# A change to a kernel

A Trainium2 kernel in Tile. Each change is traced through the code before it is run; then its result is given, and at the end why.

## The inputs

From the reference program:

~~~python
D_MODEL = 2048
BATCH = 1
SEQ = 512
DEPTH = 1
CTX_LEN = 256
GRID_W = 64
D_MIX = D_MODEL
S5_WIDTH = D_MIX // 2
S5_GROUP = 16
S5_GROUPS = S5_WIDTH // S5_GROUP
S5_STATE = 64
DN_WIDTH = D_MIX - S5_WIDTH
DN_HEAD_DIM = 128
DN_HEADS = DN_WIDTH // DN_HEAD_DIM
DN_CONV = 5
DN_CHUNK = 64
N_IN = S5_WIDTH + 4 * DN_WIDTH + 4 * DN_HEADS
N_EXPERTS = 16
EXPERT_FF = D_MODEL // 2
EC_CAPACITY_FACTOR = 2
DEEPNORM_ALPHA = (2 * DEPTH) ** 0.25
DEEPNORM_BETA = (8 * DEPTH) ** -0.25
LN_EPS = 1e-5
RMS_EPS = 1e-6
kernel_name = "hybrid_s5_gdn_ec_dit_trunk"
_first_inputs = setup_inputs
_narrow_inputs = setup_inputs
~~~

The reference program's inputs, by name, type and shape:

~~~text
x: float32 [1, 512, 2048]
c: float32 [1, 2048]
ctx: float32 [1, 256, 2048]
c_ctx: float32 [2048]
ada_w: float32 [1, 2048, 12288]
ada_b: float32 [1, 12288]
w_in: float32 [1, 2048, 5152]
w_out: float32 [1, 2048, 2048]
s5_lam_re: float32 [1, 2, 64, 64]
s5_lam_im: float32 [1, 2, 64, 64]
s5_log_step: float32 [1, 2, 64]
s5_b_re: float32 [1, 2, 64, 64, 16]
s5_b_im: float32 [1, 2, 64, 64, 16]
s5_c_re: float32 [1, 2, 64, 16, 64]
s5_c_im: float32 [1, 2, 64, 16, 64]
s5_d: float32 [1, 1024]
s5_glu_w: float32 [1, 1024, 1024]
s5_glu_b: float32 [1, 1024]
dn_conv_w: float32 [1, 5, 3072]
dn_a_log: float32 [1, 2, 8]
dn_dt_bias: float32 [1, 2, 8]
dn_norm_w: float32 [1, 128]
ln1_g: float32 [1, 2048]
ln1_b: float32 [1, 2048]
ln2_g: float32 [1, 2048]
ln2_b: float32 [1, 2048]
router_w: float32 [1, 2048, 16]
exp_w1: float32 [1, 16, 2048, 1024]
exp_w3: float32 [1, 16, 2048, 1024]
exp_w2: float32 [1, 16, 1024, 2048]
~~~

## The kernel

This version passes the check below. Parts that the changes do not touch are left out, as marked.

~~~python
import itertools, math
PR=[12, 12, 5, 10, 3]
from contextlib import ExitStack
import numpy as np
import concourse.bass as bass
import concourse.tile as tile
from concourse import mybir
from concourse.masks import make_identity
F32 = mybir.dt.float32
F32R = mybir.dt.float32r
I32 = mybir.dt.int32
AF = mybir.ActivationFunctionType
# ... lines 13 to 16 left out
MUL, ADD, SUB = ALU.mult, ALU.add, ALU.subtract
D = 2048
# ... lines 19 to 22 left out
KT = D // 128
# ... lines 24 to 26 left out
ALPHA = 2.0 ** 0.25
# ... lines 28 to 31 left out
def ap(t, off, dims):
    return bass.AP(tensor=t.tensor, offset=t.offset + off, ap=[list(d) for d in dims])
def bc(a, shape):
    return a.to_broadcast(shape)
def mp(K, shape=(128, 4, 128), tag="mp"):
    return K.ps.tile(list(shape), F32, name=tag, tag=tag, bufs=K.banks[tag])
def pp(K, n=512):
    t = K.ps.tile([128, 512], F32, name="pp", tag="pp", bufs=K.banks["pp"])
    return t[:, :n]
def rsqrt(K, pool, y, x, shape, tag="rs"):
    V = K.nc.vector
    b = pool.tile(shape, I32, name=tag + "b")
    t = pool.tile(shape, F32, name=tag + "t")
    V.tensor_single_scalar(b, x.bitcast(I32), 1, op=ALU.arith_shift_right)
# ... lines 46 to 48 left out
        V.tensor_tensor(t, y, y, op=MUL)
        V.tensor_tensor(t, t, x, op=MUL)
        V.scalar_tensor_tensor(y, t, 1.5, y, op0=ADD, op1=MUL)
def exp_acc(K, pool, y, x, shape, tag="xa"):
    V = K.nc.vector
# ... lines 54 to 63 left out
    V.tensor_tensor(y, y, r, op=MUL)
    V.tensor_scalar(t, t, 127.0, 8388608.0, op0=ADD, op1=MUL)
# ... lines 66 to 68 left out
    V.scalar_tensor_tensor(y, y, 1.0, n.bitcast(F32), op0=ADD, op1=MUL)
    V.scalar_tensor_tensor(y, x, -87.3, y, op0=ALU.is_ge, op1=MUL)
def cmul(V, o, a, b, t):
    V.tensor_tensor(o[0], a[0], b[0], op=MUL)
    V.tensor_tensor(t, a[1], b[1], op=MUL)
    V.tensor_tensor(o[0], o[0], t, op=SUB)
    V.tensor_tensor(o[1], a[0], b[1], op=MUL)
    V.tensor_tensor(t, a[1], b[0], op=MUL)
    V.tensor_tensor(o[1], o[1], t, op=ADD)
def constants(K):
    nc = K.nc
    cp = K.const
    K.ident = cp.tile([128, 128], F32, name="ident")
    make_identity(nc, K.ident)
    with K.tc.tile_pool(name="ctmp", bufs=1) as tp:
# ... lines 84 to 86 left out
        K.sel32 = cp.tile([128, 32], F32, name="sel32")
        nc.vector.tensor_scalar(K.sel32, i2, 0.0, None, op0=ALU.is_equal)
        K.sel16 = K.sel32[:, 0:16]
# ... lines 90 to 92 left out
        K.eye16 = cp.tile([128, 16], F32, name="eye16")
        nc.vector.tensor_scalar(K.eye16, i16, 0.0, None, op0=ALU.is_equal)
# ... lines 95 to 97 left out
        K.par = cp.tile([128, 2], F32, name="par")
        nc.vector.tensor_scalar(K.par[:, 0:1], t, 0.0, None, op0=ALU.is_equal)
        nc.vector.tensor_scalar(K.par[:, 1:2], t, 16.0, None, op0=ALU.is_equal)
        K.i16 = cp.tile([96, 16, 16], F32, name="i16")
        g = tp.tile([96, 16, 16], I32, name="tg")
        nc.gpsimd.iota(g, pattern=[[1, 16], [-1, 16]], base=0, channel_multiplier=0)
        nc.vector.tensor_scalar(K.i16, g, 0.0, None, op0=ALU.is_equal)
    K.half = cp.tile([128, 2], F32, name="half")
    nc.gpsimd.memset(K.half, 0.0)
    nc.gpsimd.memset(K.half[0:64, 0:1], 1.0)
    nc.gpsimd.memset(K.half[64:128, 1:2], 1.0)
def cond_params(K, I, p0):
# ... lines 110 to 115 left out
    K.cT = K.const.tile([128, KT, 32], F32, name="cT", tag="cT")
# ... lines 117 to 119 left out
    nc.scalar.activation(th, pc, AF.Tanh, scale=0.5)
    nc.scalar.activation(xh, pc, AF.Copy, scale=0.5)
    nc.vector.scalar_tensor_tensor(K.cT[:, :, 0:2].rearrange("p k m -> p m k"), th, 1.0, xh, op0=ADD, op1=MUL)
def small_params(K, I, p0):
# ... lines 124 to 129 left out
    K.cols = K.const.tile([128, 128], F32, name="cols")
    nc.vector.tensor_copy(K.cols[:, 0:96], pc)
def more_params(K, I, p0):
# ... lines 133 to 137 left out
    for i, nm in enumerate(("ln1_g", "ln1_b")):
        nc.sync.dma_start(r2[9 + 16 * i:25 + 16 * i], I[nm].rearrange("(k p) -> k p", p=128))
    pc = mp(K, (128, 41))
    T.transpose(pc, r2, K.ident[:41, :41])
    nc.vector.tensor_copy(K.cols[:, 96:128], pc[:, 9:41])
    K.glub = K.const.tile([128, 8], F32, name="glub")
    nc.scalar.activation(K.glub, pc[:, 0:8], AF.Copy, scale=0.5)
    K.nw = K.const.tile([128, 1], F32, name="nw")
# ... lines 146 to 148 left out
    K.cw = K.const.tile([128, 5, 24], F32, name="cw")
# ... lines 150 to 152 left out
    K.gbias = K.const.tile([64, 1], F32, name="gbias")
    K.nega = K.const.tile([64, 1], F32, name="nega")
# ... lines 155 to 160 left out
    exp_acc(K, p0, K.nega, al, [64, 1], tag="na")
    nc.vector.tensor_scalar(K.nega, K.nega, -1.0, None, op0=MUL)
def ada_chunk(K, I, pool, c0, nk=8, bufs=2):
# ... lines 164 to 166 left out
    for k0 in range(0, KT, nk):
        aw = pool.tile([128, nk, 512], F32, name="aw", tag="aw", bufs=bufs)
        nc.sync.dma_start(aw, ap(src, c0 + k0 * 128 * 6 * D, [[6 * D, 128], [128 * 6 * D, nk], [1, 512]]))
# ... lines 170 to 181 left out
def ada_cols(K, I, pool, c0, dst, m, **kw):
# ... lines 183 to 187 left out
    nc.vector.tensor_tensor(dst, pm, bc(K.cols[:, cb:cb + 4][:, :, None], [128, 4, m]), op=ADD)
    yield from ()
def ada_vec(K, I, pool, c0, dst, m, nk, bufs):
    nc = K.nc
    V = nc.vector
    acc = pool.tile([128, 512], F32, name="part2", bufs=1)
    for k0 in range(0, KT, nk):
        aw = pool.tile([128, nk, 512], F32, name="aw", tag="aw", bufs=bufs)
        nc.sync.dma_start(aw, ap(I["ada_w"], c0 + k0 * 128 * 6 * D, [[6 * D, 128], [128 * 6 * D, nk], [1, 512]]))
        for kk in range(nk):
            c = K.cT[:, k0 + kk, 0:1]
            if k0 + kk == 0:
                V.tensor_scalar(acc, aw[:, kk], c, None, op0=MUL)
            else:
                V.scalar_tensor_tensor(acc, aw[:, kk], c, acc, op0=MUL, op1=ADD)
# ... lines 203 to 205 left out
    V.transpose(t, acc)
# ... lines 207 to 212 left out
    V.tensor_tensor(dst, pm, K.cols[:, cb:cb + 4][:, :, None], op=ADD)
def ada_pair(K, I, pool, c0, dst, n):
# ... lines 215 to 219 left out
    for k0 in range(0, KT, nk):
        aw = pool.tile([128, 512 * AWK[1]], F32, name="aw", bufs=AWB)[:, 0:2 * w * nk].rearrange("p (k s c) -> p k s c", k=nk, s=2)
        for s in range(2):
            nc.sync.dma_start(aw[:, :, s], ap(src, (1 - s) * D + c0 + k0 * 128 * 6 * D, [[6 * D, 128], [128 * 6 * D, nk], [1, w]]))
# ... lines 224 to 229 left out
    for s in range(2):
        cb = (1 - s) * KT + c0 // 128
        nc.vector.tensor_tensor(dst[:, s], pm[:, n * s:n * s + n], bc(K.cols[:, cb:cb + n][:, :, None], [128, n, 2]), op=ADD)
    nc.vector.tensor_scalar(dst[:, 0], dst[:, 0], 1.0, None, op0=ADD)
def phase_in(K, I, accp, keep):
    nc = K.nc
    T, V = nc.tensor, nc.vector
# ... lines 237 to 239 left out
    with K.tc.tile_pool(name="p0", bufs=1) as p0:
# ... lines 241 to 246 left out
        def columns(xt, k0, n, load):
            c0 = 128 * (k0 % 4)
            if load:
                for b in range(4):
                    nc.sync.dma_start(xt[:, b, c0:c0 + load], ap(I["x"], 16 * b * D + 128 * k0, [[D, 16], [64 * D, 8], [1, load]]))
                nc.sync.dma_start(xt[:, 4:6, c0:c0 + load], ap(I["ctx"], 128 * k0, [[D, 128], [128 * D, 2], [1, load]]))
# ... lines 253 to 263 left out
        for k0, n in steps:
# ... lines 265 to 304 left out
def add_to(V, acc, x, first):
    if first:
        V.tensor_copy(acc, x)
    else:
        V.tensor_tensor(acc, acc, x, op=ADD)
def split_w(K, src, off, pitch, nk, M=128, pool=None):
# ... lines 311 to 314 left out
    wr, wh, wl = (p.tile([128, full * 128], dt, name=nm, bufs=b)[:, :nk * M].rearrange("p (k m) -> p k m", k=nk)
                  for p, nm, dt, b in ((K.wx, "wrx", F32, 1) if K.wx and K.nsp % 3 == 2 else (wp, "wr", F32, wb[0]), (wp, "wh", F32R, wb[1]), (wp, "wl", F32R, wb[1])))
# ... lines 317 to 326 left out
    S.pl = pp(K)
    S.pc = pp(K, NC) if ctx else None
    for k0 in range(0, KT, K.wk):
# ... lines 330 to 337 left out
    S = Ctx()
# ... lines 339 to 344 left out
    S = Ctx()
# ... lines 346 to 372 left out
def gates(K, tp):
    nc = K.nc
    V, A = nc.vector, nc.scalar
    K.tm = K.gtp.tile([128, 6, 128], F32, name="tm")
# ... lines 377 to 381 left out
    for a, n in ((0, NL), (NL, NC)):
        gb = tp.tile([128, NL], F32, name="gb")[:, :n]
        nc.sync.dma_start(gb, K.pab[:, a:a + n])
        x, e, z, z2, q = (tp.tile([64, NL], F32, name=nm, tag=tag)[:, :n] for nm, tag in (("gx", "gx"), ("ge", "ge"), ("gz", "gz"), ("gz2", "gz2"), ("gq", "grh")))
# ... lines 386 to 388 left out
        A.activation(e, e, AF.Exp, scale=-1.0)
        V.tensor_scalar(z, e, 2.0, None, op0=ADD)
        V.reciprocal(z, z)
        V.tensor_tensor(z, z, e, op=MUL)
        V.tensor_tensor(z2, z, z, op=MUL)
# ... lines 394 to 396 left out
        V.scalar_tensor_tensor(q, q, 2.0, z, op0=ADD, op1=MUL)
        V.scalar_tensor_tensor(q, x, 0.0, q, op0=ALU.max, op1=ADD)
        V.tensor_scalar(q, q, K.nega, None, op0=MUL)
# ... lines 400 to 407 left out
    K.neg = K.gtp.tile([128, 6, 64], F32, name="neg")
    A.activation(K.neg, K.tm[:, :, 0:64], AF.Exp)
    V.tensor_scalar(K.neg, K.neg, -1.0, None, op0=MUL)
def conv_silu(K, col, parts, out, th, eng):
    nc = K.nc
    N = sum(n for _, _, n in parts)
    for p, a, n in parts:
        nc.scalar.activation(out[:, a:a + n], p, AF.Identity, scale=K.cw[:, 2, col:col + 1])
# ... lines 416 to 424 left out
    K.ZW = []
    for i in range(2):
        K.ZW.append((K.dn.tile([128, 12, 128], F32, name=f"zw{i}"), K.dn.tile([128, 6, 64], F32, name=f"xt{i}")))
    K.M32 = K.dn.tile([128, 12, 32], F32, name="m32")
# ... lines 429 to 434 left out
def dn_front(K, h, S):
    nc = K.nc
    dn, tm = K.dn, K.tm
    V, A, G, T = nc.vector, nc.scalar, nc.gpsimd, nc.tensor
# ... lines 439 to 444 left out
    be = [tm[:, :, 64 + 32 * d + h] for d in range(2)]
    S.kd = dn.tile([128, 2, 6], F32, name="kd", bufs=3)
    S.gl = dn.tile([128, 2, 6], F32, name="gl", bufs=3)
    dts = []
    for d in range(2):
# ... lines 450 to 459 left out
        G.affine_select(dt, dt, pattern=[[0, 6], [1, 128]], compare_op=ALU.is_ge, fill=-1e30, base=0, channel_multiplier=-1)
# ... lines 461 to 466 left out
    S.rn = rn = dn.tile([128, 10], F32, name="rn", bufs=3)
    S.kn = kn = dn.tile([128, 6, 128], F32, name="kn", bufs=3)
# ... lines 469 to 476 left out
    S.qT = qT = dn.tile([128, NL], F32, name="qT", bufs=2)
# ... lines 478 to 488 left out
    S.kT = kT = dn.tile([128, NT], F32, name="kT", bufs=1)
# ... lines 490 to 495 left out
    S.U = U = dn.tile([128, 12, 128], F32, name="U", bufs=2)
# ... lines 497 to 509 left out
    S.Ub = dn.tile([96, 16, 16], F32, name="Ub", tag="dO", bufs=2)
    nc.sync.dma_start(S.Ub, ap(us, 0, [[UP // 8, 96], [128, 16], [1, 16]]))
    S.qk = qk = dn.tile([128, 2, 4, 128], F32, name="qk", bufs=2)
    dq = qk[:, 1]
    G.tensor_tensor(dq, gb[:, 0:4], bc(gc[1][:, 0:4][:, :, None], [128, 4, 128]), op=SUB)
    G.affine_select(dq, dq, pattern=[[0, 4], [-1, 128]], compare_op=ALU.is_ge, fill=-1e30, base=0, channel_multiplier=1)
# ... lines 516 to 521 left out
    V.tensor_tensor(dq, pqk, dq, op=MUL)
# ... lines 523 to 533 left out
    S.qd = []
# ... lines 535 to 539 left out
    S.vt = vt = dn.tile([128, 6, 128], F32, name="vt", bufs=2)
# ... lines 541 to 549 left out
    V, A, T = nc.vector, nc.scalar, nc.tensor
# ... lines 551 to 568 left out
    for pr in range(2):
# ... lines 570 to 647 left out
    V, A, G, T = nc.vector, nc.scalar, nc.gpsimd, nc.tensor
# ... lines 649 to 652 left out
    S.po = po = mp(K, tag="po")
# ... lines 654 to 696 left out
def dn_finish(K, h, S):
    nc = K.nc
    dn = K.dn
    V, A, T = nc.vector, nc.scalar, nc.tensor
# ... lines 701 to 704 left out
    A.activation(zs, pz, AF.Copy, scale=0.5)
    A.activation(pz, pz, AF.Tanh, scale=0.5)
    V.scalar_tensor_tensor(zs, pz, 1.0, zs, op0=ADD, op1=MUL)
# ... lines 708 to 715 left out
    V.tensor_tensor(so, so, sc, op=MUL)
    V.tensor_tensor(so, so, sc, op=MUL)
    V.tensor_scalar(so, so, 1.0 / 128, 1e-6, op0=MUL, op1=ADD)
    rsqrt(K, dn, f, so, [128, 4], tag="ro")
    V.tensor_tensor(f, f, sc, op=MUL)
    on = S.qk[:, 0]
# ... lines 722 to 725 left out
    S.zs = zs
# ... lines 727 to 732 left out
def merge(*parts):
    live = [[g, n, 0] for g, n in parts]
    while live:
        e = min(live, key=lambda x: x[2] / x[1])
        e[2] += 1
        try:
            next(e[0])
# ... lines 740 to 780 left out
def s5_powers(K, I, keep, p):
    nc = K.nc
    V, A, T = nc.vector, nc.scalar, nc.tensor
    sh = [128, 64]
    lam = []
    for nm in ("s5_lam_re", "s5_lam_im"):
        s = p.tile([128, 2, 64], F32, name="lrow", tag="crow1")
        for j in range(2):
            nc.scalar.dma_start(s[:, j], I[nm].rearrange("d g p -> (d g) p"))
        pt = mp(K, (128, 2, 64))
        T.transpose(pt.rearrange("p a b -> p (a b)"), s.rearrange("p a b -> p (a b)"), K.ident)
        l = keep.tile([128, 64], F32, name="l" + nm)
# ... lines 793 to 796 left out
    lg = p.tile([128, 2, 64], F32, name="lg", tag="crow1")[:, 0]
    ls = p.tile(sh, F32, name="ls")
    st = p.tile(sh, F32, name="st")
    for d in range(2):
        nc.scalar.dma_start(lg[64 * d:64 * d + 64], ap(I["s5_log_step"], 64 * d, [[0, 64], [1, 64]]))
    A.copy(ls.rearrange("p (l j) -> p j l", j=4), lg.rearrange("p (j l) -> p j l", j=4))
# ... lines 803 to 805 left out
        V.tensor_tensor(a[i], lam[i], st, op=MUL)
# ... lines 807 to 837 left out
def s5_prep(K, I, base, p, lam, Pw):
    nc = K.nc
    V, A, T = nc.vector, nc.scalar, nc.tensor
# ... lines 841 to 867 left out
    V.tensor_tensor(den, lam[0], lam[0], op=MUL)
    V.tensor_tensor(t, lam[1], lam[1], op=MUL)
    V.tensor_tensor(den, den, t, op=ADD)
    V.reciprocal(den, den)
    co = [p.tile(sh, F32, name=f"co{i}") for i in range(2)]
    V.tensor_tensor(co[0], num, lam[0], op=MUL)
    V.tensor_tensor(t, Pw[1][:, 1], lam[1], op=MUL)
    V.tensor_tensor(co[0], co[0], t, op=ADD)
    V.tensor_tensor(co[1], Pw[1][:, 1], lam[0], op=MUL)
    V.tensor_tensor(t, num, lam[1], op=MUL)
    V.tensor_tensor(co[1], co[1], t, op=SUB)
    for i in range(2):
        V.tensor_tensor(co[i], co[i], den, op=MUL)
    bt = []
    for i, nm in enumerate(("s5_b_re", "s5_b_im")):
        s = p.tile([64, 2, 64, 16], F32, name="brow", bufs=1)
        nc.scalar.dma_start(s, I[nm].rearrange("d g p c -> g d (p c)"))
# ... lines 885 to 901 left out
    for i, nm in enumerate(("s5_c_re", "s5_c_im")):
        for k in range(8):
            s = p.tile([128, 2, 64], F32, name="crow", bufs=3)
            nc.scalar.dma_start(s, I[nm][:, 8 * k:8 * k + 8].rearrange("d g c p -> (g c) d p"))
# ... lines 906 to 909 left out
            A.activation(dst, pt, AF.Copy, scale=1.0 if i == 0 else -1.0)
    return pO, bb, cT
def s5_lags(K, sp, bt, pO, bb, cT):
    nc = K.nc
    V, A, T = nc.vector, nc.scalar, nc.tensor
# ... lines 915 to 919 left out
    for i in range(2):
# ... lines 921 to 923 left out
        for d in range(2):
            A.activation(Bz[:, :, :, :, d], b4, AF.Copy, scale=K.half[:, 1 - d:2 - d])
# ... lines 926 to 946 left out
    K.ds5 = sp.tile([128, 16], F32, name="ds5")
# ... lines 948 to 952 left out
        pr = bc(pw[:, :, 0, g:g + 4].rearrange("p j g -> p g j")[:, :, :, None], sh)
# ... lines 954 to 963 left out
    V, A, G, T = nc.vector, nc.scalar, nc.gpsimd, nc.tensor
# ... lines 965 to 1020 left out
    V, A, T = nc.vector, nc.scalar, nc.tensor
# ... lines 1022 to 1024 left out
        py = mp(K, (128, 4, 64))
# ... lines 1026 to 1040 left out
    K.nc.gpsimd.tensor_tensor(lo, src, hi.bitcast(F32), op=SUB)
# ... lines 1042 to 1050 left out
def s5_gelu(K, gp):
    nc = K.nc
    V, A = nc.vector, nc.scalar
    for i in UO:
# ... lines 1055 to 1057 left out
        V.tensor_tensor(t, y, y, op=MUL)
        V.tensor_scalar(t, t, 0.044715, 1.0, op0=MUL, op1=ADD)
        V.tensor_tensor(t, t, y, op=MUL)
        A.activation(t, t, AF.Tanh, scale=math.sqrt(2.0 / math.pi))
        V.tensor_scalar(t, t, 0.5, 0.5, op0=MUL, op1=ADD)
# ... lines 1063 to 1066 left out
def s5_glu(K, I, pool):
# ... lines 1068 to 1077 left out
    for m in range(8):
# ... lines 1079 to 1085 left out
        A.activation(t, pz, AF.Tanh, scale=0.5, bias=K.glub[:, m:m + 1])
# ... lines 1087 to 1091 left out
def mix_tiles(K, I, k0, n, hi, lo):
    c = max(1, 4 // n)
    for m0 in range(0, KT, c):
        wh, wl = split_w(K, I["w_out"], 128 * m0 + k0 * 128 * D, D, n, M=128 * c)
# ... lines 1096 to 1101 left out
def mix_parts(K, I, gp, parts):
    nc = K.nc
    V, A = nc.vector, nc.scalar
    for k0, n in parts:
# ... lines 1106 to 1109 left out
        for m, pz in mix_tiles(K, I, k0, n, hi, lo):
            y = K.Y[:, m]
            if k0 == 0:
                A.activation(y, pz, AF.Copy, scale=K.g1[:, m])
            else:
                V.scalar_tensor_tensor(y, pz, K.g1[:, m], y, op0=MUL, op1=ADD)
            if k0 == 4:
                x = gp.tile([128, NL], F32, name="opr", bufs=OPB)
                nc.sync.dma_start(x, K.xTd[:, m])
                V.scalar_tensor_tensor(y, x, ALPHA, y, op0=MUL, op1=ADD)
            yield
def ada_rest(K, I):
    nc = K.nc
    cols = [K.const.tile([128, KT, 1], F32, name=f"ada{s}") for s in range(2, 6)]
    K.g1, K.sh2, K.sc2, K.g2 = cols
    for s, dst in zip(range(2, 6), cols):
        for ch in range(4):
            f = ada_vec if 4 * (s - 2) + ch in AV else ada_cols
            yield from f(K, I, K.ada, s * D + ch * 512, dst[:, 4 * ch:4 * ch + 4], 1, nk=K.nka[0], bufs=K.nka[1])
# ... lines 1129 to 1131 left out
def router_prep(K, I, pool):
    nc = K.nc
    V, T = nc.vector, nc.tensor
    lg, lb = K.cols[:, 96:112], K.cols[:, 112:128]
    K.A = K.const.tile([128, KT], F32, name="colA")
    K.B = K.const.tile([128, KT], F32, name="colB")
    V.tensor_tensor(K.A, lg, K.sc2[:, :, 0], op=MUL)
    V.tensor_tensor(K.B, lb, K.sc2[:, :, 0], op=MUL)
# ... lines 1140 to 1159 left out
    for i, nm in enumerate(("ln2_g", "ln2_b")):
        nc.sync.dma_start(r2[16 * i:16 * i + 16], I[nm].rearrange("(k p) -> k p", p=128))
# ... lines 1162 to 1165 left out
def mixer_out(K, I, p3, gp):
# ... lines 1167 to 1171 left out
    for m, pz in mix_tiles(K, I, *PARTS[-1], *K.opz):
        t = gp.tile([128, NL], F32, name="opr", bufs=OPB) if m % 2 else p3.tile([128, NL], F32, name="yT", bufs=YB)
        ts.append(t)
        if m % MA[0] in MA[1]:
            A.activation(t, pz, AF.Copy, scale=K.g1[:, m])
# ... lines 1177 to 1198 left out
    nm = p3.tile([128, 4], F32, name="nmr")
    V.scalar_tensor_tensor(nm, K.mv[:, :, 0], -1.0, K.rstd, op0=MUL, op1=MUL)
    for b in range(4):
        A.activation(K.y[:, :, b], K.y[:, :, b], AF.Identity, scale=K.rstd[:, b:b + 1], bias=nm[:, b:b + 1])
# ... lines 1203 to 1215 left out
    V.tensor_tensor(l, pl, l, op=SUB)
    V.tensor_tensor(l, l, bc(K.rstd[:, :, None], sh), op=MUL)
    V.tensor_tensor(l, l, bc(K.sW[:, 1:2, :], sh), op=ADD)
    mx = p3.tile([128, 4], F32, name="lmx")
    V.tensor_reduce(mx, l, axis=AX.X, op=ALU.max)
    V.tensor_tensor(l, l, bc(mx[:, :, None], sh), op=SUB)
    e = p3.tile(sh, F32, name="lex")
    exp_acc(K, p3, e, l, sh)
    V.tensor_reduce(mx, e, axis=AX.X, op=ADD)
    V.reciprocal(mx, mx)
    V.tensor_tensor(K.aff, e, bc(mx[:, :, None], sh), op=MUL)
    pt = mp(K, (NE, 4, 128))
    for b in range(4):
        T.transpose(pt[:, b], K.aff[:, b], K.ident)
    w = p3.tile([NE, NL], F32, name="wk", tag="yT", bufs=3)
    V.tensor_copy(w.rearrange("e (r w) -> e w r", r=8), pt.rearrange("e b (w r) -> e (b w) r", r=8))
    m8 = p3.tile([NE, 8], F32, name="m8", bufs=2)
    for i in range(8):
        V.max(out=m8, in_=w)
        V.match_replace(out=w, in_to_replace=m8, in_values=w, imm_value=-1.0)
    s = p3.tile([NE, NL], F32, name="sl", tag="yT", bufs=3)
    c = p3.tile([NE, NL], F32, name="cu", tag="yT", bufs=3)
    sl = p3.tile([NE, NL], F32, name="slt", tag="yT", bufs=3)
    one = p3.tile([NE, 1], F32, name="one16")
    nc.gpsimd.memset(one, 1.0)
    V.tensor_scalar(s, w, 0.0, None, op0=ALU.is_lt)
    V.tensor_tensor_scan(c, bc(one, [NE, NL]), s, 0.0, op0=MUL, op1=ADD)
    V.tensor_tensor(c, c, s, op=MUL)
    V.tensor_scalar(sl.rearrange("e (w r) -> e r w", r=8), c.rearrange("e (r w) -> e r w", r=8), -1.0, None, op0=ADD)
    pt = mp(K, (128, 4, NE))
    for b in range(4):
        T.transpose(pt[:, b], sl[:, 128 * b:128 * b + 128], K.ident[:NE, :NE])
    V.tensor_copy(K.slot, pt)
def gather(K, pr, ep, S):
    nc = K.nc
    V, A, T = nc.vector, nc.scalar, nc.tensor
    oh = ep.tile([128, 4, 2, 64], F32, name="oh")
    for a in range(2):
        V.tensor_tensor(oh[:, :, a], bc(K.iota64[:, None, :], [128, 4, 64]), bc(K.slot[:, :, 2 * pr + a:2 * pr + a + 1], [128, 4, 64]), op=ALU.is_equal)
    S.oh = ohf = oh.rearrange("p b a s -> p b (a s)")
    S.selT = ep.tile([128, KT, 128], F32, name="selT")
    for q in range(4):
        pg = pp(K).rearrange("p (a b) -> p a b", a=4)
        for j in range(4):
            k = 4 * q + j
            for b in range(4):
                T.matmul(pg[:, j], K.y[:, k, b], ohf[:, b], start=(b == 0), stop=(b == 3))
        for j in range(4):
            k = 4 * q + j
            A.activation(S.selT[:, k], pg[:, j], AF.Identity, scale=K.A[:, k:k + 1], bias=K.B[:, k:k + 1])
        yield
def load(K, shape, src, gate=None, n=None):
    if gate is None and K.pre:
        return K.pre.pop(0)
    i, K.nw_ = K.nw_, K.nw_ + 1
    if 0 <= i - K.nws < NWX:
        t = K.wy.tile(shape, F32, name=f"wy{i}")
    else:
        t = K.ws.tile(shape, F32, name="ws", tag="ws", bufs=K.nws)
    if gate is not None:
        K.nc.gpsimd.tensor_copy(t[:, 0, 0:1], gate)
    t = t[:, :n]
    K.nc.sync.dma_start(t, src)
    return t
def load_in(K, I, pr, k0, w, a, gate=None):
    return load(K, [128, 2, FF], ap(I[("exp_w1", "exp_w3")[w]], (2 * pr + a) * D * FF + k0 * 128 * FF, [[FF, 128], [128 * FF, 2], [1, FF]]), gate)
def begin(K, I, gates):
    n = len(K.pre)
    for i, g in enumerate(gates, n):
        K.pre.append(load_in(K, I, 0, 2 * (i // 4), i // 2 % 2, i % 2, g))
def slots(K, pr, S):
    V, A, T = K.nc.vector, K.nc.scalar, K.nc.tensor
    S.G = K.ep2.tile([128, NL], F32R, name="G")
    pg = pp(K)
    for b in range(4):
        T.transpose(pg[:, 128 * b:128 * b + 128], S.oh[:, b], K.ident)
    A.copy(S.G, pg)
    pg = pp(K, 2)
    for b in range(4):
        T.matmul(pg, S.oh[:, b], K.aff[:, b, 2 * pr:2 * pr + 2], start=(b == 0), stop=(b == 3))
# ... lines 1296 to 1302 stand in the diff
        ws = {}
        for w in range(2):
# ... lines 1305 to 1310 stand in the diff
                    for a in range(2):
                        T.matmul(acc4[2 * w + c][64 * a:64 * a + 64], S.selT[:, k, 64 * a:64 * a + 64], ws[w, a][:, kk, 512 * c:512 * c + 512],
                                 start=(k == 0), stop=(k == KT - 1), tile_position=(0, 64 * a))
        if k0 + 2 < KT:
            fill(k0 // 2 + 1)
def hidden(K, S, fill):
    nc = K.nc
    V, A, T = nc.vector, nc.scalar, nc.tensor
    acc4 = S.acc4
    hid = K.ep2.tile([128, 2, 512], F32, name="hid", tag="row", bufs=2)
    for c in range(2):
        A.activation(hid[:, c], acc4[c], AF.Tanh, scale=0.5)
        V.scalar_tensor_tensor(hid[:, c], hid[:, c], 1.0, acc4[c], op0=ADD, op1=MUL)
        V.scalar_tensor_tensor(hid[:, c], hid[:, c], 0.5, acc4[2 + c], op0=MUL, op1=MUL)
    fill()
    S.hT = K.ep2.tile([128, 8, 128], F32, name="hT")
    for c in range(2):
        pt = pp(K).rearrange("p (a b) -> p a b", a=4)
        for j in range(4):
            T.transpose(pt[:, j], hid[:, c, 128 * j:128 * j + 128], K.ident)
        A.copy(S.hT[:, 4 * c:4 * c + 4], pt)
def load_out(K, I, pr, a, f, n, c0, w):
    return load(K, [128, n, w], ap(I["exp_w2"], (2 * pr + a) * D * FF + f * 128 * D + c0, [[D, 128], [128 * D, n], [1, w]]))
def expert_out(K, I, pr, S, fill):
    T = K.nc.tensor
    step = 0
    for h in range(2):
        acc = [mp(K, (128, 512)) for _ in range(2)]
        for f0 in range(0, 8, 2):
            ws = [load_out(K, I, pr, a, f0, 2, 1024 * h, 1024) for a in range(2)]
            for f in range(2):
                for c in range(2):
                    for a in range(2):
                        T.matmul(acc[c][64 * a:64 * a + 64], S.hT[:, f0 + f, 64 * a:64 * a + 64], ws[a][:, f, 512 * c:512 * c + 512],
                                 start=(f0 + f == 0), stop=(f0 + f == 7), tile_position=(0, 64 * a))
            step += 1
            if step < 8:
                fill(step)
        for c in range(2):
            gated(K, S, 2 * h + c, acc[c])
    fill(8)
def expert_last(K, I, pr, S):
    T = K.nc.tensor
    acc = [mp(K, (128, 512)) for _ in range(2)]
    for f0 in range(0, 8, 2):
        ws = [load_out(K, I, pr, a, f0, 2, 0, 1024) for a in range(2)]
        for f in range(2):
            for c in range(2):
                for a in range(2):
                    T.matmul(acc[c][64 * a:64 * a + 64], S.hT[:, f0 + f, 64 * a:64 * a + 64], ws[a][:, f, 512 * c:512 * c + 512],
                             start=(f0 + f == 0), stop=(f0 + f == 7), tile_position=(0, 64 * a))
    for c in range(2):
        gated(K, S, c, acc[c])
    step = 0
    finish_rows(K)
    K.fin = []
    for c in range(2, 4):
        acc = mp(K, (128, 512))
        for f0, n in ((0, 4), (4, 4)) if c == 2 else ((0, 4), (4, 2), (6, 2)):
            ws = [load_out(K, I, pr, a, f0, n, 512 * c, 512) for a in range(2)]
            for f in range(n):
                for a in range(2):
                    T.matmul(acc[64 * a:64 * a + 64], S.hT[:, f0 + f, 64 * a:64 * a + 64], ws[a][:, f], start=(f0 + f == 0), stop=(f0 + f == 7),
                             tile_position=(0, 64 * a))
            if step < 3:
                scatter_chunk(K, S, step)
            for b in ((0,), (1, 2), (3,), ())[min(step, 3)]:
                fin = mp(K, (128, 512), "po") if b == 0 else pp(K) if b == 3 else mp(K, (128, 512))
                T.matmul(fin, K.ident, K.acc[:, b, 1536:2048], start=True, stop=False)
                K.fin.append(fin)
            step += 1
        gated(K, S, c, acc, c == 3)
    scatter_chunk(K, S, 3, True)
def gated(K, S, c, acc, end=False):
    nc = K.nc
    t = K.ep2.tile([128, 2, 512], F32R, name="yp", tag="row", bufs=2)
    y = K.ep2.tile([128, 512], F32, name="ypf")
    nc.vector.scalar_tensor_tensor(y, acc, S.gc, K.g2r[:, 512 * c:512 * c + 512], op0=MUL, op1=MUL)
    nc.scalar.copy(t[:, 0], y)
    (nc.vector if end else nc.gpsimd).tensor_tensor(t[:, 1], y, t[:, 0].bitcast(F32), op=SUB)
    S.yp[c] = t
def scatter_chunk(K, S, c, end=False):
    s = slice(512 * c, 512 * c + 512)
    t = S.yp.pop(c)
    for b in range(4):
        ps = K.fin[b] if end else pp(K)
        for i in range(2):
            K.nc.tensor.matmul(ps, S.G[:, 128 * b:128 * b + 128], t[:, i], start=not end and i == 0, stop=i == 1)
        if not end:
            K.nc.vector.tensor_tensor(K.acc[:, b, s], K.acc[:, b, s], ps, op=ADD)
        if K.st2 is not None:
            K.nc.vector.bn_stats(K.st2[:, b, c], ps if end else K.acc[:, b, s])
            if not end:
                K.nc.gpsimd.tensor_tensor(K.acc[:, b, s], K.acc[:, b, s], K.lg2[:, s], op=MUL)
def on_rows(K, dst, cols, scale=1.0, n=4):
    for q in range(n):
        pt = pp(K)
        for j in range(4):
            K.nc.tensor.transpose(pt[:, 128 * j:128 * j + 128], bc(cols[:, 4 * q + j:4 * q + j + 1], [128, 128]), K.ident)
        K.nc.scalar.activation(dst[:, 512 * q:512 * q + 512], pt, AF.Copy, scale=scale)
def acc_start(K, I, pool):
# ... lines 1412 to 1424 stand in the diff
    on_rows(K, K.g2r, K.g2[:, :, 0])
    yield
def finish_prep(K, I, ep):
    nc = K.nc
    G = nc.gpsimd
    t = K.yh("ln2", F32).rearrange("p (a q) n -> p a (q n)", a=4)
    K.lg2, K.x6 = t[:, 0], t[0:6, 1]
    for i, nm in enumerate(("ln2_g",) * 4 + ("ln2_b",) * 2):
        nc.sync.dma_start(K.x6[i:i + 1], I[nm][None, :])
    i6 = t[0:6, 2, 40:41].bitcast(I32)
    K.s6 = t[0:6, 2, 32:34]
    G.iota(i6, pattern=[[0, 1]], base=0, channel_multiplier=1)
    nc.vector.tensor_single_scalar(i6, i6, 1, op=ALU.bitwise_and)
    nc.vector.tensor_scalar(K.s6[:, 0:1], i6, 1.0, None, op0=MUL)
    nc.vector.tensor_scalar(K.s6[:, 1:2], i6, -2.0, 1.0, op0=MUL, op1=ADD)
    K.n6 = t[:, 2, 0:24].rearrange("p (b r) -> p b r", b=4)
    G.memset(K.n6, 1.0)
    on_rows(K, K.lg2, K.ln2[:, 0])
def finish_rows(K):
    nc = K.nc
    K.row6 = K.ws.tile([128, D], F32R, name="row6", tag="ws", bufs=K.nws)[0:6]
    nc.scalar.copy(K.row6, K.x6)
    nc.gpsimd.tensor_scalar(K.x6, K.x6, K.s6[:, 0:1], 1.0, op0=MUL, op1=MUL)
    nc.vector.scalar_tensor_tensor(K.row6, K.row6.bitcast(F32), K.s6[:, 1:2], K.x6, op0=MUL, op1=ADD)
def finish(K, I, O, ep):
    nc = K.nc
    V, A, T = nc.vector, nc.scalar, nc.tensor
    mv = ep.tile([128, 4, 2], F32, name="mv2")
    for b in range(4):
        V.bn_aggr(mv[:, b], K.st2[:, b].rearrange("p a b -> p (a b)"))
    ve = ep.tile([128, 4], F32, name="ve2")
    rs = ep.tile([128, 4], F32, name="rs2")
    V.tensor_scalar(ve, mv[:, :, 1], 1e-5, None, op0=ADD)
    rsqrt(K, ep, rs, ve, [128, 4])
    nm = ep.tile([128, 4], F32, name="nm2")
    nh = ep.tile([128, 4], F32R, name="nh2", tag="ve2")
    V.scalar_tensor_tensor(nm, mv[:, :, 0], -1.0, rs, op0=MUL, op1=MUL)
    V.tensor_copy(nh, nm)
    V.tensor_copy(K.n6[:, :, 0:2], bc(nh.bitcast(F32)[:, :, None], [128, 4, 2]))
    V.tensor_tensor(K.n6[:, :, 2:4], bc(nm[:, :, None], [128, 4, 2]), bc(nh.bitcast(F32)[:, :, None], [128, 4, 2]), op=SUB)
    pt = mp(K)
    for b in range(4):
        T.transpose(pt[0:6, b, :], K.n6[:, b], K.ident)
# ... lines 1468 to 1475 stand in the diff
                s = slice(512 * c, 512 * c + 512)
                x = K.acc[:, b, s]
                ps = pp(K) if c % 2 else mp(K, (128, 512))
                T.matmul(ps, l6[:, b], K.row6[:, s], start=True, stop=True)
                if c == 3:
                    V.tensor_tensor(x, x, ps, op=ADD)
                elif c == 0 and b:
                    w = ep.tile([128, 512], F32, name="w6", tag="oh")
                    A.activation(x, x, AF.Copy, scale=rs[:, b:b + 1])
                    A.copy(w, ps)
                    nc.gpsimd.tensor_tensor(x, x, w, op=ADD)
                else:
                    V.scalar_tensor_tensor(x, x, rs[:, b:b + 1], ps, op0=MUL, op1=ADD)
            s = slice(1024 * h, 1024 * h + 1024)
            nc.sync.dma_start(ap(O, 16 * b * D + 1024 * h, [[D, 16], [64 * D, 8], [1, 1024]]), K.acc[:, b, s])
def hybrid_trunk_kernel(tc, I, O):
    nc = tc.nc
    K = Ctx()
    K.nc, K.tc = nc, tc
    with ExitStack() as es:
        P = lambda *a, **k: es.enter_context(tc.tile_pool(*a, **k))
        K.const = P(name="const", bufs=1)
        pss = ExitStack()
        K.ps = pss.enter_context(tc.tile_pool(name="psp", bufs=1, space=PSUM))
        K.adb = "pp"
        K.banks = dict(mp=1, pp=1, early=4, tr=2)
        dr = P(name="dr", bufs=1, space=DRAM)
        K.xTd = dr.tile([128, KT, NL], F32, name="xTd")
        K.gsc = dr.tile([64, NT], F32, name="gsc")
        K.pab = dr.tile([128, NT], F32, name="pab")
        K.us = [dr.tile([12 * UP], F32, name=f"us{i}") for i in range(2)]
        K.z16 = [[dr.tile([96, 256], F32, name=f"z16{i}{w}") for w in range(2)] for i in range(2)]
        K.dnd = dr.tile([8, 128, NL], F32, name="dnd")
        K.pj = [dr.tile([128, NT], F32, name=f"pj{i}") for i in range(32)]
        K.us5 = dr.tile([G5, 16, 8, 96], F32, name="us5")
        K.tp = dr.tile([4, 8, 16, 2, 128], F32, name="tp5")
        K.tb = dr.tile([16, 16, 4, 2, 128], F32, name="tb5")
        K.cl = [dr.tile([128, 8, 2, 128], F32, name=f"cl5{i}") for i in range(8)]
        K.lmd = dr.tile([128, 256], F32, name="lmd")
        K.k2 = dr.tile([G5, 16, 2, 9, 16], F32, name="k2")
        K.gd = dr.tile([8, 128, NL], F32, name="gd")
        K.s5d = dr.tile([8, 128, NL], F32, name="s5d")
        K.yd = dr.tile([G5, 16, 8, 64], F32, name="yd")
        constants(K)
        right = lambda name: tc.tile_pool(name=name, bufs=1, side="right", reuse_waits="tile")
        left = lambda name: tc.tile_pool(name=name, bufs=1, reuse_waits="tile")
        yhp = es.enter_context(right("yh"))
        K.yh = lambda name, dt=F32R: yhp.tile([128, KT, NL], dt, name=name, tag="yh")
        ws = es.enter_context(ExitStack())
        K.wp = ws.enter_context(right("w"))
        K.nsp, K.sv = 0, SV[0]
        K.wb, K.wk = (2,2), 4
        hl, hc, us, mos, adas, vk, vh = (ExitStack() for _ in range(7))
        hinl = hl.enter_context(right("hinl"))
        K.up = us.enter_context(right("u"))
        hinc = hc.enter_context(right("hinc"))
        K.hin = [(K.yh("hi"), hinl.tile([128, KT, NL], F32R, name="lo")),
                 tuple(hinc.tile([128, KT, NC], F32R, name=w) for w in ("hic", "loc"))]
        def put_u(i, pl, pc):
            ue = K.up.tile([128, 8, 96], F32, name="ue", bufs=2)
            nc.scalar.copy(ue[:, :, 32:96].rearrange("p s (r w) -> p w s r", r=8), pl.rearrange("p (w s r) -> p w s r", w=8, s=8))
            nc.vector.tensor_copy(ue[:, :, 0:32].rearrange("p s k -> p k s"), pc.rearrange("p (k s) -> p k s", s=8))
            o = (32 * (i % 2) + i // 2) * 12288
            nc.sync.dma_start(ap(K.us5, o, [[4 * 12288, 8], [768, 16], [1, 768]]), ue.rearrange("p a b -> p (a b)"))
        s5k = vk.enter_context(left("s5k"))
        K.wx = None
        wxs = es.enter_context(ExitStack())
        with left("acc") as accp:
            uts, par = phase_in(K, I, accp, s5k)
            for i, (pl, pc) in enumerate(uts):
                put_u(i, pl, pc)
        K.wx = wxs.enter_context(right("wx"))
        pss.close()
        K.ps = pss.enter_context(tc.tile_pool(name="psx", bufs=1, space=PSUM, reuse_waits="tile"))
        K.adb = "ada"
        K.sv = SV[1]
        K.banks = dict(mp=4, pp=3, ada=1)
        ada = ada_rest(K, I)
        K.nka = NKB
        with right("ada1") as K.ada:
            for _ in range(NN[0]):
                next(ada)
            with left("s5par") as base:
                with left("s5tmp") as tmp:
                    pars = s5_prep(K, I, base, tmp, *par)
                for _ in range(NN[1]):
                    next(ada)
# ... lines 1563 to 1567 left out
                for _ in range(NN[2]):
                    next(ada)
                for _ in range(NN[3]):
                    next(ada)
# ... lines 1572 to 1576 left out
            with left("s5a") as t:
                st = s5_states(K, t, VT)
                for i, (_, n, _) in enumerate(CHAINS):
                    for _ in range(n // 2):
                        next(st)
# ... lines 1582 to 1587 left out
                s5_local(K, t2, Y)
            with left("s5b") as t2:
                s5_outputs(K, t2, VT, Y)
        vh.close()
        K.gtp = vk.enter_context(left("gtp"))
        with left("glu") as gp:
            s5_gelu(K, gp)
            gates(K, gp)
        for h in range(8):
            merge((proj_store(K, I, 1, h), 1))
            merge((proj_store(K, I, 2, h), 1))
        for w, h in PRE:
            merge((proj_store(K, I, w, h), 1))
        wxs.close()
        hc.close()
        pss.close()
        K.ps = pss.enter_context(tc.tile_pool(name="psy", bufs=1, space=PSUM, reuse_waits="tile"))
        K.banks = dict(zip(('front','inv','scan0','scan1','po','pp','ada'), [1, 1, 1, 1, 1, 2, 1]))
        with left("dn") as K.dn:
            K.dnb = 2
            dn_persist(K)
            K.wx = K.dn
            K.sv = SV[2]
            Sh = [Ctx() for _ in range(8)]
            todo = REST
            for t in range(10):
                run = []
                if 0 <= t - 2 < 8:
                    run.append((dn_scan(K, t - 2, Sh[t - 2]), PR[0]))
                if 0 <= t - 1 < 8:
                    run.append((dn_inverse(K, t - 1, Sh[t - 1]), PR[1]))
                    run.append((dn_values(K, t - 1, Sh[t - 1]), PR[2]))
                if t < 8:
                    run.append((dn_front(K, t, Sh[t]), PR[3]))
                if todo:
                    now, todo = todo[:4], todo[4:]
                    run.append((chain(*(proj_store(K, I, w, h) for w, h in now)), PR[4] * len(now)))
                elif K.hin:
                    K.hin = None
                    us.close()
                    hl.close()
                    K.mo = mos.enter_context(right("mo"))
                    gp = mos.enter_context(right("mix"))
                    ad = adas.enter_context(right("ada2"))
                merge(*run)
            K.ada = ad
            K.nka = NKA
            merge((ada, (17 - NA) * AR), (chain(s5_glu(K, I, gp), mix_parts(K, I, gp, PARTS[:2])), 42))
            adas.close()
            zp = mos.enter_context(right("zp"))
            router_prep(K, I, zp)
            K.opz = operand(zp, PARTS[-1][1], "z")
            merge((mix_parts(K, I, gp, PARTS[2:-1]), 17))
            for i, k in enumerate(range(PARTS[-1][0], 16)):
                split_op(K, K.opz[0][:, i], K.opz[1][:, i], Sh[k - 8].zs)
        K.wx = None
        vk.close()
        pss.close()
        K.ps = P(name="psz", bufs=1, space=PSUM, reuse_waits="tile")
        K.banks = dict(mp=4, pp=3, po=1)
        K.nws = NWS
        K.ws = P(name="ws", bufs=1, reuse_waits="tile")
        with tc.tile_pool(name="p3", bufs=1, reuse_waits="tile") as p3:
            i64 = p3.tile([128, 64], I32, name="i64")
            nc.gpsimd.iota(i64, pattern=[[1, 64]], base=0, channel_multiplier=0)
            nc.vector.tensor_copy(K.iota64, i64)
            K.pre, K.nw_ = [], 0
            begin(K, I, [K.Y[:, 15 - (NG - 1 - i) * YS, 0:1] for i in range(NG)])
            plog = mixer_out(K, I, p3, gp)
            mos.close()
            ws.close()
            wy = ExitStack()
            K.wy = wy.enter_context(right("wy"))
            route(K, plog, p3)
        with tc.tile_pool(name="ep", bufs=1, reuse_waits="tile") as ep, ExitStack() as e2s:
            es.enter_context(tc.manual_schedule(engines={mybir.EngineType.PE}))
            K.st2 = None
            S = [Ctx() for _ in range(8)]
            nxt = gather(K, 0, ep, S[0])
            next(nxt)
# ... lines 1668 to 1683 stand in the diff
                    slots(K, pr, S[pr])
                nxt = gather(K, pr + 1, ep, S[pr + 1]) if pr < 7 else iter(())
                hidden(K, S[pr], lambda: next(nxt, None))
                if pr == 7:
                    K.st2 = ep.tile([128, 4, 4, 6], F32, name="st2")
                    expert_last(K, I, pr, S[pr])
                    break
                if pr == 0:
                    begun = acc_start(K, I, K.ep2)
# ... lines 1693 to 1704 stand in the diff
        "s5_b_re", "s5_b_im", "s5_c_re", "s5_c_im", "s5_d", "s5_glu_w", "s5_glu_b", "dn_conv_w", "dn_a_log",
        "dn_dt_bias", "dn_norm_w", "ln1_g", "ln1_b", "ln2_g", "ln2_b", "router_w", "exp_w1", "exp_w3", "exp_w2"]
_WHOLE = ("x", "c", "ctx", "c_ctx")
_OUTS = [((1, NL, D), "float32")]
def kernel(**inputs):
    import concourse.bacc as _bacc
    from concourse.bass_utils import run_bass_kernel_spmd as _run
    nc = _bacc.Bacc("TRN2", target_bir_lowering=False, num_devices=1)
    arrays, I = {}, {}
    for name in _INS:
        a = np.ascontiguousarray(inputs[name])
        arrays[f"in_{name}_dram"] = a
        t = nc.dram_tensor(f"in_{name}_dram", a.shape, mybir.dt.from_np(a.dtype), kind="ExternalInput").ap()
        I[name] = t if name in _WHOLE else t[0]
    outs = []
    for i, (shape, dtype) in enumerate(_OUTS):
        outs.append(nc.dram_tensor(f"out_{i}_dram", shape, mybir.dt.from_np(np.dtype(dtype)), kind="ExternalOutput").ap())
    with tile.TileContext(nc, schedule_with_timeline_sim=True) as tc:
        hybrid_trunk_kernel(tc, I, outs[0])
    r = _run(nc, [arrays], core_ids=[0])
    return r.results[0]["out_0_dram"]
~~~

## The check

Each version is built for the chip and then run in the instruction-level simulator with its race detector on. The run must end, and the outputs must be finite and agree with the reference within bounds. A version can fail by a data race, a semaphore race, a deadlock, NaN or inf, wrong values, a read of memory that it has not written, or a refusal by the build. The simulator fills memory that was never written with NaN and refuses most reads of bytes that still belong to an earlier tile. Tile gives a tile its slot at its first write; tiles of one tag take their slots in the order in which the code first writes them, while other ready work may be reordered; a deadlock over slots is found when the kernel is built. The race detector takes semaphore waits and drains, with what follows from them, as order. Queue order serves between TensorE's matmuls and transposes, except in the row-tile case below; on another engine it does not order a compute instruction's write after an earlier compute instruction's read, whatever the distance. It also counts as data races, when nothing orders them, two engines on one PSUM bank and 32-partition quadrant, reads included; two matmuls from different row tiles of one tiling mode into one bank and quadrant; and two Pool instructions in which different Q7 cores both read or both write the same 16 partitions, the cores being counted from each operand's start partition. A wait on an engine's compute instruction covers its earlier compute instructions. Most reads of SBUF or PSUM bytes last written under another tensor's name are refused, padding included.

## Change 1, to the kernel above

~~~diff
--- before.py
+++ after.py
@@ -1296,7 +1296,7 @@
     S.gc = K.ep2.tile([128, 1], F32, name="gc", bufs=2)
     for a in range(2):
         V.tensor_copy(S.gc[64 * a:64 * a + 64], pg[64 * a:64 * a + 64, a:a + 1])
-def expert_in(K, I, pr, S, fill):
+def expert_in(K, I, pr, S, fill, half):
     T = K.nc.tensor
     S.acc4 = acc4 = [mp(K, (128, 512)) for _ in range(4)]
     for k0 in range(0, KT, 2):
@@ -1305,6 +1305,8 @@
             for a in range(2):
                 ws[w, a] = load_in(K, I, pr, k0, w, a)
         for w in range(2):
+            if w:
+                half(k0 // 2)
             for kk in range(2):
                 k = k0 + kk
                 for c in range(2):
@@ -1412,13 +1414,14 @@
     nc = K.nc
     K.acc = pool.tile([128, 4, D], F32, name="acc")
     lb = K.ws.tile([128, 2, FF], F32, name="ln1b", tag="ws", bufs=K.nws).rearrange("p a b -> p (a b)")
-    on_rows(K, lb, K.cols[:, 112:128], ALPHA)
+    nc.sync.dma_start(lb, ap(I["ln1_b"], 0, [[0, 128], [1, D]]))
+    nc.scalar.activation(lb, lb, AF.Copy, scale=ALPHA)
     for h in range(2):
         lg = pool.tile([128, 8, 128], F32, name="ln1g", tag="row", bufs=2)
-        on_rows(K, lg.rearrange("p k c -> p (k c)"), K.cols[:, 96 + 8 * h:104 + 8 * h], ALPHA, 2)
+        nc.sync.dma_start(lg.rearrange("p k c -> p (k c)"), ap(I["ln1_g"], 1024 * h, [[0, 128], [1, 1024]]))
         s = slice(1024 * h, 1024 * h + 1024)
         for b in range(4):
-            nc.vector.tensor_tensor(K.acc[:, b, s].rearrange("p (k c) -> p k c", k=8), K.y[:, 8 * h:8 * h + 8, b], lg, op=MUL)
+            nc.vector.scalar_tensor_tensor(K.acc[:, b, s].rearrange("p (k c) -> p k c", k=8), K.y[:, 8 * h:8 * h + 8, b], ALPHA, lg, op0=MUL, op1=MUL)
             (nc.vector if b % 2 else nc.gpsimd).tensor_tensor(K.acc[:, b, s], K.acc[:, b, s], lb[:, s], op=ADD)
     yield
     K.g2r = pool.tile([128, D], F32, name="g2r", tag="g2r")
@@ -1468,8 +1471,10 @@
     l6 = K.ep2.tile([128, 4, 128], F32R, name="l6", tag="ypf")[0:6]
     A.copy(l6, pt[0:6])
     s = slice(1536, 2048)
+    rf = nm
+    V.scalar_tensor_tensor(rf, K.n6[:, :, 3], 0.0, rs, op0=MUL, op1=ADD)
     for b in range(4):
-        V.scalar_tensor_tensor(K.acc[:, b, s], K.fin[b], rs[:, b:b + 1], K.lg2[:, s], op0=MUL, op1=MUL)
+        V.scalar_tensor_tensor(K.acc[:, b, s], K.fin[b], rf[:, b:b + 1], K.lg2[:, s], op0=MUL, op1=MUL)
     for b in range(4):
         for h in range(2):
             for c in (2 * h, 2 * h + 1):
@@ -1668,16 +1673,13 @@
             for pr in range(8):
                 S[pr].yp = {}
                 def fill_in(step):
-                    if pr == 0:
-                        if step in (1, 3, 5):
-                            next(nxt)
-                    elif step == 2:
+                    if pr and step == 2:
                         scatter_chunk(K, S[pr - 1], 2)
                         slots(K, pr, S[pr])
                         scatter_chunk(K, S[pr - 1], 3)
                     elif pr == 7 and step == 4:
                         finish_prep(K, I, ep)
-                expert_in(K, I, pr, S[pr], fill_in)
+                expert_in(K, I, pr, S[pr], fill_in, lambda step: next(nxt) if pr == 0 and step in (1, 3, 5) or pr == 1 and step in (1, 3, 5) else None)
                 if pr == 0:
                     wy.close()
                     K.ep2 = e2s.enter_context(right("ep2"))
@@ -1693,12 +1695,13 @@
                 def fill_out(step):
                     if pr == 0 and step in (1, 2):
                         next(begun)
-                    if step == 3:
+                    if pr and step == 3:
                         next(nxt)
                     if step == (8 if pr == 0 else 7):
                         for c in range(2):
                             scatter_chunk(K, S[pr], c)
-                            next(nxt)
+                            if pr:
+                                next(nxt)
                 expert_out(K, I, pr, S[pr], fill_out)
             finish(K, I, O, ep)
 _INS = ["x", "c", "ctx", "c_ctx", "ada_w", "ada_b", "w_in", "w_out", "s5_lam_re", "s5_lam_im", "s5_log_step",
~~~

### Trace

1. The diff, in order.
 - `expert_in` gets a `half` argument, called with `k0 // 2` before the `w == 1` matmuls.
 - `acc_start`: `lb` (tag `ws`) and `lg` (tag `row`, 2 slots) are filled by sync DMA from `ln1_b` and `ln1_g` instead of by `on_rows`. `lb` is scaled in place by ACT, and ALPHA for `lg` moves into a Vector `scalar_tensor_tensor`.
 - `finish`: `rf = nm` is overwritten with `K.n6[:, :, 3] * 0.0 + rs` and used as the scalar on `K.fin`.
 - `fill_in`: the `pr == 0` advances of `nxt` go, and a lambda passed as `half` advances it for pr 0 and 1 at steps 1, 3, 5.
 - `fill_out`: the advances of `nxt` at pr 0 go.

2. Generator count, pr 0. `gather` yields once per q, four times in all. `next(nxt)` before the loop makes q=0, which is `selT` k 0..3. The new calls come at k0=2 (step 1), k0=6 (step 3) and k0=10 (step 5), making k 4..7, 8..11 and 12..15. Is any read ahead of its write? k0=2 reads k 2,3; k0=4 is the first to read k 4. k0=8 first reads k 8, after the call at k0=6. k0=12 first reads k 12, after the call at k0=10. Four advances, no StopIteration, every column written first.

3. Generator count, pr 1. `nxt = gather(K, 1, ...)` is bound after `expert_in` of pr 0, and `hidden` advances it once (q=0). `fill_out` with pr 0 now skips it at step 3 and at step 8, so q 1..3 remain. The lambda reads `nxt` and `pr` at call time: in `expert_in` of pr 1 it meets this same generator and advances it three times at k0=2, 6, 10. The coverage is that of step 2. Total four.

4. Generator count, pr 2 to 7. At pr 1, `hidden` makes q=0 of `gather(2)`, `if pr and step == 3` q=1, and step 7 two more; four before `expert_in` of pr 2, where the lambda returns None. pr 6 does likewise for 7. At pr 7 `nxt` is `iter(())`, `hidden` uses a default, and the loop breaks after `expert_last`.

5. Does the late `gather(1)` collide with one-slot tiles? `oh` of pr 1 is written in `hidden(0)`, after `slots(0)`, which stands right after `expert_in(0)` on the pr 0 path as far as printed. It is then read by gather at k0=2, 6, 10 and by `slots(1)` at fill step 2. The next `oh` comes from `gather(2)` in `hidden(1)`, later than all of them. `selT` of pr 1 is first written in `hidden(0)`, after the last `expert_in(0)` matmul in code order; the next `selT` is in `hidden(1)`. `K.y` is read later than before, yet gathers up to pr 7 read it too, and `K.yh("ln2", F32)` comes only at pr 7 step 4. Closed.

6. PSUM at the `half` point. The `acc4` tiles hold the four `mp` banks with open groups; the gather group writes a `pp` bank. The Trainium skill's page on PSUM says a starting matmul clears bits only in its own bank and the quadrants it writes, so an interleaved start in a `pp` bank leaves `acc4` alone. Inside `acc4`, `w=0` uses banks 0 and 1, `w=1` banks 2 and 3, and the halves a=0 and a=1 occupy different quadrants. `tile_position=(0, 64 * a)` keeps row position 0, so no different row tiles meet in one bank.

7. Can the three `pp` slots deadlock at pr 1? At k0=2 gather q=1 takes one slot, and its release needs four ACT copies into `selT`, which depend only on that PE group. After k0=2, fill step 2 runs `scatter_chunk(…, 2)`, `slots(1)`, `scatter_chunk(…, 3)`. In `slots`, `A.copy(S.G, pg)` must wait for the old `G`, read by chunk 3, so one slot stays held. The second `pg` is released by the two `gc` copies, and chunk 3's four `ps` tiles rotate through the two remaining slots, released by Vector and, at most, its stats reads. The next gather use is at k0=6, after chunk 3 in PE order. So no added PE instruction stands inside that window; q=1 is ahead of it and q=2 behind. Its ACT reads of q=1 do not depend on `G`. No cycle.

8. `lb` values. Formerly `on_rows` made `lb[:, 128k+j] = cols[j, 112+k] * ALPHA`, and `more_params` loads `ln1_b` as `"(k p) -> k p"` into rows 25..40, transposed into cols 112..127. That equals `ln1_b[128k+j]`. The new source `[[0, 128], [1, D]]` gives the same on each partition; 2*FF = 2048 = D, so the tile is filled completely. The source step of 0 is a repeated read, which the Trainium skill's DMA page permits. The 128 partitions are outermost, and a row of 8 KiB is contiguous, so descriptor counts are small. `activation(lb, lb, Copy, scale=ALPHA)` reads a whole DMA-written tile in place; Tile places the wait.

9. `lg` values. For h=0, offset 0 and for h=1 offset 1024, length 1024 = 8*128; both within 2048. Formerly cols 96+8h..103+8h, the same elements times ALPHA. Now `(K.y * ALPHA) * lg` carries ALPHA once, and `lb` carries it once: `ALPHA*(y*g + b)` as before, with rounding differences only. Operands are `[128, 8, 128]` SBUF views starting at partition 0, with one immediate: legal on Vector, and no quadrant mismatch.

10. Slots for the new DMAs. In `row`, `hid(0)` holds one slot, `lg` h=0 takes the other, and h=1 needs one released by the `hid` transposes, already earlier in PE order. `lb` takes its `ws` turn at `fill(1)` of `expert_out(0)`, after the f0=0 loads and matmuls. Could the sync queue stall behind `lb` while PE needs a load queued behind it? The slot `lb` wants is held by an earlier `ws` tile whose readers come earlier in PE order and whose load is ahead of it in tag order. PE thus frees it without the later loads. The `yp` tiles of tag `row` come after the Vector reads of `lg`. No cycle. Removing `on_rows` takes away PE transposes, their ACT copies and `pp` tiles; `K.acc` still depends on `lb`, `lg` through tracked tiles.

11. `begun`. `acc_start` yields twice, at steps 1 and 2 of `fill_out` for pr 0; the second makes `g2r` before `gated` at the end of h=0 (after step 4). `K.acc` is written before `scatter_chunk(S[0], 0)` at step 8. Intact.

12. `rf`. `nm` is read by the `n6[:, :, 2:4]` instruction, and the new write to `nm` follows it in code; Tile tracks the write after read. Does any later line want the old mean? The printed remainder of `finish` uses `rs`, `l6`, `K.row6`, `K.acc`, not `nm`. `K.n6[:, :, 3]` was written by the `2:4` subtract as `nm - nh`, finite when `nm` is, so times 0.0 plus `rs` gives exactly `rs`. Shapes are all `[128, 4]`, fp32, in SBUF. `rf[:, b:b + 1]` is a pointer scalar read after a tracked write; the Vector page warns a same-engine read needs a semaphore, which Tile supplies. `K.fin` reads keep one PSUM tensor input. The delay depends only on Vector work that already precedes, so the held `po`, `mp` and `pp` banks are still released.

13. Weighing. No new tile, hence no growth in space. The riskiest new access is the read of `selT` at k0=4, 8, 12 of pr 1, since its columns are now made during that very pass; it is closed by `half(k0 // 2)` at k0=2, 6, 10, one iteration ahead. Next is the sync DMA into `lb`, closed by step 10. Nothing found leads to a failure; the forecast is a pass, with some doubt left to slot scheduling.

Verdict before the run: it passes the check (chance of passing: 88 in 100).

### Result

The version passed the check. It also gave the right result on a Trainium2 chip.

## Why change 1 passed

A near version deadlocked:

~~~text
DeadlockException: Deadlock detected!
Tile ln2_20586 (needed by I-20587, InstDMACopy from kernel.py::1436) is waiting for a slot of tag 'yh' of pool 'yh' (bufs=1); all of that tag's slots are held by mixed_14768.
Tile ws_20717 (needed by I-20718, InstDMACopy from kernel.py::1278) is waiting for a slot of tag 'ws' (without tag= or offset=, a tile's tag is its name) of pool 'ws' (bufs=13); all of that tag's slots are held by ws_20622, ws_20624, ws_20626, ws_20628, ws_20646, ws_20648, ws_20650, ws_20652, ws_20691, ws_20693, ws_20695, ws_20697, ws_20715.
[cut]
~~~

From that version to this one:

~~~diff
--- before.py
+++ after.py
@@ -1680,5 +1680,5 @@
                     elif pr == 7 and step == 4:
                         finish_prep(K, I, ep)
-                expert_in(K, I, pr, S[pr], fill_in, lambda step: next(nxt) if step in (1, 3, 5) else None)
+                expert_in(K, I, pr, S[pr], fill_in, lambda step: next(nxt) if pr == 0 and step in (1, 3, 5) or pr == 1 and step in (1, 3, 5) else None)
                 if pr == 0:
                     wy.close()
@@ -1696,7 +1696,11 @@
                     if pr == 0 and step in (1, 2):
                         next(begun)
+                    if pr and step == 3:
+                        next(nxt)
                     if step == (8 if pr == 0 else 7):
                         for c in range(2):
                             scatter_chunk(K, S[pr], c)
+                            if pr:
+                                next(nxt)
                 expert_out(K, I, pr, S[pr], fill_out)
             finish(K, I, O, ep)
~~~

The fragile place is the last read of `K.y`. `finish_prep` writes `K.yh("ln2", F32)` into the single `yh` slot, at fill step 4 of pr 7, after the k0=6 matmuls. That slot frees only when every reader of the tile in it is done. The message names the holder as `mixed_14768`, likely the tile behind `K.y`.

In the near version the lambda advanced `nxt` at steps 1, 3, 5 for every pr. The gather for pr 7 then still had its q=3 matmuls, which read `K.y`, at k0=10, after `finish_prep`. PE keeps code order under `manual_schedule`. The `on_rows(K, K.lg2, K.ln2[:, 0])` there needs four `pp` tiles from three banks, and each is released by an ACT write into the `ln2` tile. That write needs the slot which the later PE matmuls must free: a cycle. The full `ws` list likely follows from PE stopping; the message is cut.

Here the lambda stops after pr 1. `if pr and step == 3` and the `if pr:` advances finish the pr 7 gather in `expert_out` of pr 6, so all `K.y` reads precede `finish_prep`. The rule, one slot held until its tile's last reader, comes from the code's one-buffer pool and the message.

The trace in hindsight. The forecast was right. Steps 4 and 5 decided it: four advances before `expert_in` of pr 7, and `ln2` only "at pr 7 step 4". Step 5 took for granted which tile of tag `yh` backs `K.y`; its creation is left out, and the message's `mixed_14768` fits. It also placed `slots(0)` only "as far as printed". Step 13 ranked the `selT` reads at pr 1 first, while the near run shows the `yh` slot to be the closer danger. The result settles the slot-scheduling doubt left in step 13 for this version, including the `lb` DMA of step 10 and the `pp` rotation of step 7.

To carry over. When reads of a tile are moved later in a manually ordered PE stream, find the next tile of its one-slot tag and check that the last read, in the final loop trip too, stands before any PE work that depends on that next tile.
